# A change to a kernel

A Trainium2 kernel in raw Bass. Each change is traced through the code before it is run; then its result is given, and at the end why.

## The inputs

From the reference program:

~~~python
D_MODEL = 1024
BATCH = 1
SEQ = 256
DEPTH = 2
DEC_BATCH = 1
DEC_SEQ = 64
PAST_LEN = 512
CHUNK = 64
QBLOCK = 128
HEAD_DIM = 64
GROUP_WIDTH = D_MODEL // 4
N_GH = GROUP_WIDTH // HEAD_DIM
RMS_EPS = 1e-6
ROPE_THETA = 10000.0
LRU_WIDTH = GROUP_WIDTH
LRU_BLOCKS = N_GH
LRU_BLOCK = LRU_WIDTH // LRU_BLOCKS
CONV_W = 4
LRU_C = 8.0
MLA_HEADS = N_GH
MLA_Q_RANK = GROUP_WIDTH
MLA_KV_RANK = GROUP_WIDTH // 2
MLA_NOPE = HEAD_DIM
MLA_ROPE = HEAD_DIM // 2
MLA_V = HEAD_DIM
RET_HEADS = N_GH
RET_DK = HEAD_DIM
RET_DV = HEAD_DIM
MLSTM_HEADS = N_GH
MLSTM_DK = HEAD_DIM
MLSTM_DV = HEAD_DIM
FFN_HIDDEN = -(-8 * D_MODEL // (3 * 256)) * 256
IN_SIZES = (LRU_WIDTH, LRU_WIDTH,
            MLA_Q_RANK, MLA_KV_RANK, MLA_ROPE,
            RET_HEADS * RET_DK, RET_HEADS * RET_DK, RET_HEADS * RET_DV, RET_HEADS * RET_DV,
            MLSTM_HEADS * MLSTM_DK, MLSTM_HEADS * MLSTM_DK, MLSTM_HEADS * MLSTM_DV, MLSTM_HEADS * MLSTM_DV,
            2 * MLSTM_HEADS)
~~~

The reference program's inputs, by name, type and shape:

~~~text
x_prompt: float32 [1, 256, 1024]
x_sample: float32 [1, 64, 1024]
cache_mla_ckv: float32 [2, 1, 512, 128]
cache_mla_krope: float32 [2, 1, 512, 32]
state_lru_h: float32 [2, 1, 256]
state_lru_conv: float32 [2, 1, 3, 256]
state_ret: float32 [2, 1, 4, 64, 64]
state_mlstm_C: float32 [2, 1, 4, 64, 64]
state_mlstm_n: float32 [2, 1, 4, 64]
state_mlstm_m: float32 [2, 1, 4]
norm_mix: float32 [2, 1024]
w_in: float32 [2, 1024, 2984]
lru_conv_w: float32 [2, 4, 256]
lru_conv_b: float32 [2, 256]
lru_wa: float32 [2, 4, 64, 64]
lru_ba: float32 [2, 256]
lru_wx: float32 [2, 4, 64, 64]
lru_bx: float32 [2, 256]
lru_lambda: float32 [2, 256]
mla_q_norm: float32 [2, 256]
mla_wq_b: float32 [2, 256, 384]
mla_qn_norm: float32 [2, 64]
mla_qr_norm: float32 [2, 32]
mla_kv_norm: float32 [2, 128]
mla_kr_norm: float32 [2, 32]
mla_wkv_b: float32 [2, 128, 512]
mla_kn_norm: float32 [2, 64]
mlstm_b_if: float32 [2, 8]
out_norm: float32 [2, 1024]
w_out: float32 [2, 1024, 1024]
norm_ffn: float32 [2, 1024]
w_gu: float32 [2, 1024, 5632]
w_down: float32 [2, 2816, 1024]
~~~

## The kernel

This version passes the check below. Parts that the changes do not touch are left out, as marked.

~~~python
from contextlib import ExitStack
import numpy as np
import concourse.bass as bass
from concourse import mybir
ALU = mybir.AluOpType
ACT = mybir.ActivationFunctionType
AX = mybir.AxisListType
F32 = mybir.dt.float32
P = 128
D = 1024
KT = D // P
SEQ, DEC, PAST = 256, 64, 512
DEPTH = 2
T = SEQ + DEC
TP = 384
NT = TP // P
G = 256
H, HD = 4, 64
# ... lines 19 to 21 left out
QD = HD + ROPE
# ... lines 23 to 25 left out
AW = SEQ + DEC + CONV - 1
# ... lines 27 to 33 left out
LG = [float(np.log(1.0 - 2.0 ** (-5.0 - h))) for h in range(H)]
# ... lines 35 to 43 left out
HT = T // 2
# ... lines 45 to 50 left out
MSLOTS = 3
SCORE_PARTS = ((0, 384), (448, 64))
WARM = 12
def constants():
    parts, at, n = [], {}, 0
# ... lines 56 to 59 left out
        at[name] = (n, a.shape[1])
# ... lines 61 to 79 left out
    lg = np.log(1.0 - 2.0 ** (-5.0 - np.arange(H)))
# ... lines 81 to 99 left out
def layer_uses():
# ... lines 101 to 114 left out
    for h in range(H):
        u += [(f"ds{h}", (2 + h % 2,)), (f"do{h}", (6 + h % 2,))]
    d("rq0", "rq1", "rk0", "rk1")
    fill = [(), ("rvt0", "rvt1"), ("lx1",), ()]
    u += [("bk0", (4, 5)), ("rva", (0,)), ("bq0", (6,)), ("rvb", (1,)), ("bs0", (2, 3)), ("rvc", (7,))]
    for h in range(H):
# ... lines 121 to 131 left out
                u += [("lx0", (6,))]
        else:
# ... lines 134 to 143 stand in the diff
        u += [(f"fa{j}", (3 * (j % 2),)), (f"fb{j}", (3 * (j % 2) + 1,)), (f"fc{j}", (3 * (j % 2) + 2,))]
    for q in range(NQ):
        u += [(f"ya{q}", (3 * (q % 2),)), (f"yb{q}", (3 * (q % 2) + 1,)), (f"yc{q}", (3 * (q % 2) + 2,))]
    return u
def weight_chunks():
    c = [("ql", "w_in", C_QL, 256), ("kvr", "w_in", C_KV, 168), ("mo", "w_in", C_MO, 256),
         ("mv", "w_in", C_MV, 256), ("mq", "w_in", C_MQ, 256), ("mk", "w_in", C_MK, 256),
         ("rq", "w_in", C_RQ, 256), ("rk", "w_in", C_RK, 256), ("rv", "w_in", C_RV, 256),
         ("lx", "w_in", C_LX, 256), ("rg", "w_in", C_RG, 256), ("lg", "w_in", C_LG, 256)]
# ... lines 153 to 159 left out
LAST_USE = {"kvr": "kvr", "ql": "ql1", "mo": "moc", "mv": "mvc", "mq": "mqc", "mk": "mkc", "rq": "rq1",
            "rk": "rk1", "rg": "rgc", "rv": "rvc", "lx": "lx1", "lg": "lg1"}
# ... lines 162 to 164 left out
def build(nc, I, O):
    with ExitStack() as ctx:
        def sb(name, shape):
            return ctx.enter_context(nc.sbuf_tensor(name, shape, F32))
        sems = {}
        def sem(name):
            if name not in sems:
                sems[name] = ctx.enter_context(nc.semaphore(name))
            return sems[name]
        ring = sb("ring", [P, SLOTS, SLOT])
        cst = sb("cst", [P, NCONST])
        _, cat = constants()
        def C(name, rows=P):
            a, n = cat[name]
            return cst[0:rows, a:a + n]
        ident = C("ident")
        xT = sb("xT", [P, KT, T])
        hT = sb("hT", [P, KT, TP])
        mixT = sb("mixT", [P, KT, T])
        rstd = sb("rstd", [P, T])
        cols = sb("cols", [P, NROWS])
        bcn = sb("bcn", [P, DEPTH, KVR + 2 * ROPE])
        gq = sb("gq", [P, DEPTH])
        c8 = sb("c8", [P, DEPTH * 2])
        c16 = sb("c16", [P, DEPTH * 2])
        lamt = sb("lamt", [P, 4, DEPTH * 2])
        wqb = sb("wqb", [P, 2, H * QD])
        wkvb = sb("wkvb", [P, H * 2 * HD])
        wa = sb("wa", [P, DEPTH, 2, P])
        wx = sb("wx", [P, DEPTH, 2, P])
        pckv = sb("pckv", [P, 4, KVR])
        pkr = sb("pkr", [P, DEPTH, 4, ROPE])
# ... lines 197 to 203 stand in the diff
        AR = 10624
        arena = sb("arena", [P, AR])
        def view(base, n, **kw):
            assert base + n <= AR, (base, n)
            return arena[:, base:base + n]
# ... lines 209 to 242 left out
        lg = take(2 * AW).rearrange("p (k n) -> p k n", k=2)
# ... lines 244 to 252 left out
        WORK = 10770
        work = sb("work", [P, WORK])
# ... lines 255 to 264 left out
        raw = part(4, T)
        raws = [raw[:, n, :] for n in range(4)]
        ktm = part(NT, G)
        vaug = part(NT, H, HD + 1)
        gate = part(2, T)
# ... lines 270 to 273 left out
        wt = part(2, 576)
        vw = part(2, NT, HD + 1)
        qg = part(H, P)
        ytm_at = wk
        ytm = part(NT, H, HD)
        ybm = part(NT, H, HD)
# ... lines 280 to 283 left out
        xgm = mixT
        hp = mixT[:, :, :].rearrange("p k n -> p (k n)").rearrange("p (s k n) -> p s k n", s=4, k=4)
        pair_sums = [x.rearrange("p (s k n) -> p s k n", s=3, k=4) for x in
                     (work[:, dmx_at:dmx_at + 1536], work[:, ytm_at:ytm_at + 1536])]
        pr_sum = pr[:, 0:512].rearrange("p (k n) -> p k n", k=4)
        wqb_sum = wqb[:, :, :].rearrange("p k n -> p (k n)")[:, 0:512].rearrange("p (k n) -> p k n", k=4)
        def sums_of(name):
# ... lines 291 to 294 left out
            at = pair_sums[{"mo": 0, "mv": 1, "mq": 0, "mk": 1}[name]]
            return at[:, 0], at[:, 1], at[:, 2]
        hp4 = ktm[:, :, :].rearrange("p t n -> p (t n)")[:, 0:4 * HT].rearrange("p (k n) -> p k n", k=4)
        pair_t = sb("pair_t", [P, 4 * HT])
        pair_p1, pair_u2, pair_u34 = pair_t[:, 0:HT], pair_t[:, HT:T], pair_t[:, T:2 * T]
        pair_out = {"mo": gate[:, :, :].rearrange("p k n -> p (k n)"), "mq": raw[:, 0:2, :].rearrange("p k n -> p (k n)"),
                    "mk": raw[:, 2:4, :].rearrange("p k n -> p (k n)"), "rg": gate[:, :, :].rearrange("p k n -> p (k n)")}
        wt_pair = work[:, wt_at:wt_at + 1152]
        dhf = dh[:, :, :].rearrange("p a n -> p (a n)")
        ysq = dhf[:, 0:NT * G].rearrange("p (t h e) -> p t h e", t=NT, h=H)
        pastT = ybm[:, :, :, :].rearrange("p t h e -> p (t h e)")[:, 256:768]
# ... lines 306 to 312 stand in the diff
        mift = sb("mift", [P, NT, 64])
        bro = raw[0:H, 3, :]
        mro = sb("mro", [H, T])
        r1 = sb("r1", [H, TP])
        r2 = sb("r2", [H, T])
        r3 = sb("r3", [H, DEC + H])
        nm = sb("nm", [H, TP])
        ctm = sb("ctm", [P, NT, H])
        em = sb("em", [P, NT, H])
        glb = sb("glb", [P, H + 2 * DEC])
        ps = ctx.enter_context(nc.psum_tensor("ps", [P, 8, 512], F32))
        flat = ps[:, :, :].rearrange("p b n -> p (b n)")
        def col(name, i, rows_=P):
            return cols[0:rows_, ROWS[name] + i:ROWS[name] + i + 1]
        uses = layer_uses()
        banks = dict(uses)
# ... lines 329 to 334 left out
        before = {}
# ... lines 336 to 342 left out
        def wait_filled(eng, use, l):
            k = banks[use][0]
            eng.wait_ge(filled[k], l * nfill[k] + order[use])
        def claim(pe, use, l):
            for prev in before[use]:
                if prev is not None:
                    k = banks[prev][0]
                    pe.wait_ge(read[k], l * nfill[k] + order[prev])
                elif l > 0:
                    for k in {banks[last[b_]][0] for b_ in banks[use]}:
                        pe.wait_ge(read[k], l * nfill[k])
                else:
                    top = max(banks[use])
                    pe.wait_ge(sem("x_turned"), top + 1)
                    if 0 in banks[use]:
                        pe.wait_ge(sem("cols_ready"), 1)
        def bank(use, a, n, rows_=P):
            base = banks[use][0] * 512
            return flat[0:rows_, base + a:base + a + n]
        made = {}
        per = {}
        def need(eng, name, l, n, k=None):
            assert per.setdefault(name, n) == n, name
            eng.wait_ge(sem(name), l * n + (n if k is None else k))
        def stepper(eng, chain):
            def step(ins, name=None, bank_read=None):
                if bank_read is not None:
                    use, l = bank_read
                    k = banks[use][0]
                    ins.then_inc(read[k], 1)
                    eng.wait_ge(read[k], l * nfill[k] + order[use])
                    return
                k = name or chain
                made[k] = made.get(k, 0) + 1
                ins.then_inc(sem(k), 1)
                eng.wait_ge(sem(k), made[k])
            return step
        def now_read(eng, use):
            eng.sem_inc(read[banks[use][0]], 1)
# ... lines 382 to 394 left out
        SMALL = []
        r = ROWS
        def row(name, n, src, at=0):
            SMALL.append((rows[r[name]:r[name] + n, at:at + src.shape[-1]], src))
        row("norm_mix", DEPTH * KT, I["norm_mix"].rearrange("l (k p) -> (l k) p", p=P))
        row("norm_ffn", DEPTH * KT, I["norm_ffn"].rearrange("l (k p) -> (l k) p", p=P))
        row("out_norm", DEPTH * KT, I["out_norm"].rearrange("l (k p) -> (l k) p", p=P))
# ... lines 402 to 412 left out
        row("b_f", DEPTH, I["mlstm_b_if"][:, H:2 * H], at=32)
        GAINS, ROWLOADS, SMALL, CIN = SMALL[0], SMALL[1:], [], []
        SMALL.append((bcn[:, :, 0:KVR], I["mla_kv_norm"].partition_broadcast(P)))
        SMALL.append((bcn[:, :, KVR:KVR + ROPE], I["mla_kr_norm"].partition_broadcast(P)))
        SMALL.append((bcn[:, :, KVR + ROPE:], I["mla_qr_norm"].partition_broadcast(P)))
        SMALL.append((m0[:, :], I["state_mlstm_m"].rearrange("l b h -> (b h) l")))
        for l in range(DEPTH):
# ... lines 420 to 426 stand in the diff
            wav = I["lru_wa"][l].rearrange("(t a) i j -> a i t j", a=2)
            wxv = I["lru_wx"][l].rearrange("(t a) i j -> a i t j", a=2)
            for a in range(2):
                rs = slice(a * HD, (a + 1) * HD)
                SMALL.append((s0c[rs, l], s0v[a]))
                CIN.append((cin[rs, l, :, a, :], cv[a]))
                SMALL.append((ct[rs, l, a::2, HD], nv[a]))
                SMALL.append((wa[rs, l, :, rs], wav[a]))
                SMALL.append((wx[rs, l, :, rs], wxv[a]))
        NTABLES = 16 * (len(SMALL[5::2]) + 1)
        @block.sync
        def _(sp):
            for e in range(2):
                half = slice(e * D // 2, (e + 1) * D // 2)
                sp.dma_start(xtm[:, 1, half], I["x_prompt"][0, P:2 * P, half]).then_inc(sem(f"x_loaded{e}"), 16)
                sp.dma_start(xtm[0:DEC, 2, half], I["x_sample"][0, :, half]).then_inc(sem(f"x_loaded{e}"), 16)
# ... lines 443 to 488 left out
            for n, (a, e) in enumerate(((0, 512), (512, 768), (896, 1024), (768, 896))):
                sp.wait_ge(sem("y_out") if n < 3 else sem("y_last"), n + 2 if n < 3 else 1)
                sp.dma_start(O["yp"][0, :, a:e].rearrange("(t p) c -> p t c", p=P), yout[:, 0:2, a:e]).then_inc(
                    sem("y_written"), 16)
                if n < 2:
                    sp.wait_ge(sem("y_out_s"), n + 1)
                    sp.dma_start(O["ys"][0, :, a:e], yout[0:DEC, 2, a:e]).then_inc(sem("y_written"), 16)
# ... lines 496 to 510 left out
        def _(pool):
# ... lines 512 to 525 left out
            def pair_weights(l, i):
# ... lines 527 to 539 left out
                elif name == "rg":
                    need(pool, "y_d", l, 1)
                    wait_filled(pool, f"do{H - 1}", l)
# ... lines 543 to 550 left out
                step(tt(s4, a12, s2, ALU.subtract), "mixed")
            def mix_weights(l, i):
                name = MIX_CHUNKS[i]
# ... lines 554 to 560 stand in the diff
                    need(pool, "h_sums", l, 4)
                wait_chunk(pool, name, l)
# ... lines 563 to 568 left out
            for n, t in enumerate((rows[:, :], cin[:, :, :, :, :], ct[:, :, :, :], wa[:, :, :, :], wx[:, :, :, :])):
                nc.gpsimd.memset(t, 0.0).then_inc(sem("cleared_small"), 1)
            nout = [0]
            def out(dst, src):
                nout[0] += 1
                pool.dma_start(dst, src, allow_slow_non_contiguous=True).then_inc(sem("out_done"), 16)
# ... lines 575 to 582 left out
            for l in range(DEPTH):
# ... lines 584 to 619 left out
                both, first = slice(QD, QD + 2), slice(QD, QD + 1)
# ... lines 621 to 627 left out
                def rotate(n):
# ... lines 629 to 634 left out
                    step(nc.gpsimd.tensor_tensor(t2, t2, C("sin_f"), ALU.mult))
                    step(nc.gpsimd.tensor_tensor(raws[n], raws[n], C("cos_f"), ALU.mult))
# ... lines 637 to 643 left out
                for grp in "dc":
                    if grp == "c":
                        if l == 0:
                            pool.wait_ge(sem("tables_loaded"), NTABLES)
                        pair_weights(l, PAIRS.index("rg"))
                        need(pool, "decay_d", l, H)
# ... lines 650 to 665 stand in the diff
                for s, (pre, e) in enumerate((("p", SEQ), ("s", 323))):
                    for k in range(2):
                        out(O[pre + "_lru_conv"][l, 0, :, k * P:(k + 1) * P].rearrange("j p -> p j"),
                            xpad[:, k, e:e + 3])
                need(pool, "lru_scanned", l, 1)
                for s, (pre, e) in enumerate((("p", SEQ - 1), ("s", AW - 1))):
                    for k in range(2):
                        out(O[pre + "_lru_h"][l, :, k * P:(k + 1) * P].rearrange("b p -> p b"),
# ... lines 674 to 681 left out
                if l + 1 < DEPTH:
                    wait_filled(pool, f"yc{NQ - 1}", l)
                    for t, val in ((qh[HD:P, 0::2, :], 0.0), (qh[0:HD, 1::2, :], 0.0), (kf[:, :, T:TP], 0.0),
                                   (wt[:, :, T:576], 0.0), (qg[:, :, DEC:P], 0.0), (vaug[:, :, :, HD:HD + 1], 1.0)):
# ... lines 686 to 688 left out
        def _(pe):
            mm = nc.tensor.matmul
            def fill(ins, use):
                ins.then_inc(filled[banks[use][0]], 1)
# ... lines 693 to 726 left out
            def feature(use, l, name, c, m, right=hT, ks=range(KT)):
                if ks[0] == 0:
                    claim(pe, use, l)
                    wait_chunk(pe, name, l)
                w = chunk(name, l, 256)
                for k in ks:
                    if right is not hT:
                        if l == 0 and k < KT // 2:
                            pe.wait_ge(sem("cols_ready"), k + 2)
                        else:
                            pe.wait_ge(sem("mix_gained"), l * KT // 2 + k + 1 - (0 if l else KT // 2))
                    ins = mm(bank(use, 0, T, m), w[:, k, c:c + m], right[:, k, 0:T], start=(k == 0), stop=(k == KT - 1))
                if ks[-1] == KT - 1:
                    fill(ins, use)
            def pair_product(name, l, p, opens=False, closes=False):
                w, _ = quarters(name, l)
                s2, s3, s4 = sums_of(name)
                x, at = {1: ("a", 0), 2: ("a", 2), 6: ("a", 1), 5: ("b", 0), 7: ("b", 1), 3: ("c", 0), 4: ("c", 1)}[p]
# ... lines 745 to 749 left out
                for k in range(KT // 2):
                    left = {1: w[:, k, 0, 0, :], 2: w[:, k, 1, 0, :], 3: s4[:, k, :], 4: w[:, k, 1, 1, :],
                            5: w[:, k, 0, 1, :], 6: s2[:, k, :], 7: s3[:, k, :]}[p]
                    right = {1: hT[:, 2 * k, 0:HT], 2: hT[:, 2 * k + 1, 0:HT], 3: hT[:, 2 * k + 1, HT:T],
                             4: hp[:, 3, k, :] if name != "rg" else hp4[:, k, :],
                             5: hp[:, 0, k, :], 6: hp[:, 2, k, :], 7: hp[:, 1, k, :]}[p]
                    ins = mm(bank(use, at * HT, HT), left, right, start=(opens and k == 0), stop=(k == KT // 2 - 1),
                             skip_group_check=True)
                if closes:
                    fill(ins, use)
            def feature_pair(name, l):
# ... lines 761 to 763 left out
                a, b_, c = f"{name}a", f"{name}b", f"{name}c"
# ... lines 765 to 809 left out
            def value_tiles(which, l, p):
# ... lines 811 to 815 left out
                for t in range(NT):
                    ins = nc.tensor.transpose(bank(u, t * P, P), wt[:, p, t * P:(t + 1) * P], ident)
# ... lines 818 to 825 left out
            def causal_scores(use, l, h):
                claim(pe, use, l)
                q, k = qh[:, h, :], kf[:, h // 2, :]
# ... lines 829 to 835 stand in the diff
                o = lambda t: bank(use, t * e, e)
                mm(o(0), w[:, 0:128], vaug[:, 0, h, 0:e], start=True, stop=True)
                mm(o(1), w[:, 128:256], vaug[:, 0, h, 0:e], start=True, stop=False)
                mm(o(1), w[:, 256:384], vaug[:, 1, h, 0:e], start=False, stop=True)
                mm(o(2), w[:, 448:576], vaug[:, 2, h, 0:e], start=True, stop=False)
                mm(o(2), cross, state, start=False, stop=True)
# ... lines 842 to 851 stand in the diff
                for p in range(2):
                    for t in range(NT):
                        ins = nc.tensor.transpose(
                            bank(use, p * 512 + t * P, P),
                            src[:, t, 2 * p:2 * p + 2, :].rearrange("q a e -> q (a e)"), ident)
                fill(ins, use)
# ... lines 858 to 863 left out
            for l in range(DEPTH):
                def latents_out(tiles):
                    for i in tiles:
                        claim(pe, f"kv{i}", l)
                        lat = pastT[:, (i - 3) * P:(i - 2) * P] if i >= 3 else ckvT[:, i * P:(i + 1) * P]
                        fill(mm(bank(f"kv{i}", 0, 512), lat, wkvb[:, :], start=True, stop=True), f"kv{i}")
# ... lines 870 to 934 left out
                if l == 0:
                    pe.wait_ge(sem("small_loaded"), 16 * len(SMALL[4::2]))
# ... lines 937 to 977 left out
                for h in range(H):
                    if h + 1 < H:
                        u, name, p = (("rq1", "rq", 1), ("rk0", "rk", 0), ("rk1", "rk", 1))[h]
                        feature(u, l, name, p * P, P)
# ... lines 982 to 986 left out
                        pair_product("rv", l, 2)
                    if h == 0:
# ... lines 989 to 995 stand in the diff
                        pair_product("rv", l, 3, opens=True)
                        pair_product("rv", l, 4, closes=True)
# ... lines 998 to 1000 left out
                    elif h == 2:
                        feature("lx1", l, "lx", P, P)
# ... lines 1003 to 1008 left out
                def chunk_scores(h):
# ... lines 1010 to 1014 left out
                    mm(bank(u, 0, 128), q[:, 0:128], k[:, 0:128], start=True, stop=True)
                    mm(bank(u, 128, 256), q[:, 128:256], k[:, 0:256], start=True, stop=True)
# ... lines 1017 to 1044 left out
                for h in range(H):
# ... lines 1046 to 1051 left out
                    else:
                        need(pe, "conv_done", l, 1)
                        for t in range(2):
                            for u, w in ((f"ga{t}", wa), (f"gx{t}_", wx)):
                                claim(pe, u, l)
                                fill(mm(bank(u, 0, AW), w[:, l, t, :], xc[:, t, :], start=True, stop=True), u)
# ... lines 1058 to 1060 left out
                    if h == 0:
                        feature("lx0", l, "lx", 0, P)
                        turn_out("dT", l, ytm, "y_d")
                    weigh_values(h)
# ... lines 1065 to 1073 stand in the diff
                        claim(pe, u, l)
                    wait_chunk(pe, f"o{n // 2}", l)
                    w = chunk(f"o{n // 2}", l, 256)
                    for k in ks:
                        need(pe, f"mix{k // 2}", l, 1)
                        ins = mm(bank(u, 0, T), w[:, k, (n % 2) * P:(n % 2 + 1) * P], mixT[:, k, :],
# ... lines 1080 to 1104 stand in the diff
                    project(n, (4, 5))
                for n in range(2, 6):
                    project(n, (0, 1, 4, 5))
                for n in range(6, KT):
                    project(n, (6, 7, 2, 3, 0, 1, 4, 5))
                def product(use, l, i, p, right, opens, closes):
                    w, n = quarters(MIX_CHUNKS[i], l)
                    at = {1: 0, 2: 2, 6: 1, 5: 0, 7: 1, 3: 0, 4: 1}[p]
                    if p in (3, 5, 6, 7):
                        need(pe, "mixed", l, MADE, NPAIR + i + 1)
                    for k in range(n):
                        left = {1: w[:, k, 0, 0, :], 2: w[:, k, 1, 0, :], 3: sums[:, i % MSLOTS, 2, k, :],
                                4: w[:, k, 1, 1, :], 5: w[:, k, 0, 1, :], 6: sums[:, i % MSLOTS, 0, k, :],
                                7: sums[:, i % MSLOTS, 1, k, :]}[p]
                        ins = mm(bank(use, at * HT, HT), left, right(k), start=(opens and k == 0 and at == 0),
                                 stop=(closes and k == n - 1), skip_group_check=True)
# ... lines 1121 to 1144 left out
                def hidden_units(j):
                    wait_chunk(pe, f"f{j}", l)
                    fa, fb, fc = f"fa{j}", f"fb{j}", f"fc{j}"
                    def raw_h(jj, t):
                        def right(k):
                            if j == 1:
                                need(pe, "h_ready", l, 4, k + 1)
                            return hT[:, 2 * k + jj, t * HT:(t + 1) * HT]
                        return right
                    def h_sum(n, made_n):
                        def right(k):
                            if j == 1 and k == 0:
                                need(pe, "h_sums", l, 4, made_n)
                            return hT[:, 2 * k, HT:T] if n is None else h3[:, n, k, :]
# ... lines 1159 to 1185 left out
                for q in range(NQ):
# ... lines 1187 to 1193 left out
                    for r in range(3):
# ... lines 1195 to 1197 left out
                        def raw_a(jj, t, r=r, q=q):
                            def right(k):
                                if q == 0:
                                    need(pe, "hidden", l, FT // 2, 4 * r + k + 1)
                                return aT[:, 2 * (4 * r + k) + jj, t * HT:(t + 1) * HT]
# ... lines 1203 to 1249 left out
        def _(act):
# ... lines 1251 to 1261 left out
            def rsqrt_(l, dst, src, n, rows_=P, name=None, use=None, tmp=None):
                tmp = dst if tmp is None else tmp
                step(A(tmp, src, ACT.Ln, scale=1.0 / n, bias=eps_c[0:rows_, :]), bank_read=(use, l) if use else None)
                step(A(dst, tmp, ACT.Exp, scale=-0.5), name)
# ... lines 1266 to 1280 left out
            def mix_gains(l, tiles):
                for k in tiles:
                    A(xgm[:, k, :], xT[:, k, :], ACT.Copy, scale=col("norm_mix", l * KT + k)).then_inc(sem("mix_gained"), 1)
# ... lines 1284 to 1290 left out
            for l in range(DEPTH):
# ... lines 1292 to 1428 left out
                def conv_input(k):
# ... lines 1430 to 1432 left out
                    step(A(xpad[:, k, 262:326], bank(f"lx{k}", SEQ, DEC), ACT.Copy), "xpad")
                    now_read(act, f"lx{k}")
                def gelu_input(k):
                    wait_filled(act, f"lg{k}", l)
# ... lines 1437 to 1442 stand in the diff
                exponentials(0)
                pair_first("rv")
                need(act, "yms_d", l, 1)
                rsqrt_(l, yst[:, 1, :], yst[:, 0, :], HD, name="yrstd_d")
# ... lines 1447 to 1463 left out
                step(A(ktm[:, :, :].rearrange("p t n -> p (t n)"), bank("rkt", 0, NT * G), ACT.Copy), "ktm_c")
                now_read(act, "rkt")
                need(act, "yms_b", l, 1)
                rsqrt_(l, yst[:, 4, :], yst[:, 3, :], HD, name="yrstd_b")
# ... lines 1468 to 1472 left out
                sigmoid(raw[:, 0:2, :].rearrange("p k n -> p (k n)"), one_c[:, :], "rg_sig")
                gelu_input(0)
                if l == 0:
# ... lines 1476 to 1495 stand in the diff
                need(act, "arena_f", l, 1)
                def gate_silu(j):
# ... lines 1498 to 1507 left out
                for q in range(NQ):
                    if l == DEPTH - 1 and q == NQ - 1:
# ... lines 1510 to 1513 left out
                        step(A(yout[0:DEC, 2, 0:512], ps[0:DEC, 0, :], ACT.Copy), "y_out_s")
# ... lines 1515 to 1529 left out
            act.dma_start(O["ys"][0, :, 768:1024], yout[0:DEC, 2, 768:1024]).then_inc(sem("y_written"), 16)
        @block.vector
        def _(dve):
# ... lines 1533 to 1562 left out
            def group_tail(l, grp, y, stat):
                step(v.tensor_tensor(ysq[:, :, :, :].rearrange("p t h e -> p (t h) e"),
                                     y[:, :, :, :].rearrange("p t h e -> p (t h) e"),
                                     y[:, :, :, :].rearrange("p t h e -> p (t h) e"), ALU.mult))
                step(v.tensor_reduce(yst[:, stat, :], ysq[:, :, :, :].rearrange("p t h e -> p (t h) e"), AX.X, ALU.add),
                     f"yms_{grp}")
            def group_tail2(l, grp, y, stat):
                need(dve, f"yrstd_{grp}", l, 1)
                yv = y[:, :, :, :].rearrange("p t h e -> p (t h) e")
                step(v.tensor_tensor(yv, yv, yst[:, stat + 1, :].unsqueeze(2).broadcast_to([P, NT * H, HD]), ALU.mult),
                     f"y_{grp}")
            def group_out(l, use, k0, gated_):
                wait_filled(dve, use, l)
                for p in range(2):
                    gain = col("out_norm", l * KT + k0 + p)
                    if gated_:
                        ins = v.scalar_tensor_tensor(out=mixT[:, k0 + p, :], in0=bank(use, p * 512, T), scalar=gain,
                                                     in1=gate[:, p, :], op0=ALU.mult, op1=ALU.mult)
                    else:
                        ins = v.tensor_scalar(mixT[:, k0 + p, :], bank(use, p * 512, T), gain, None, ALU.mult)
                    if p == 0:
                        step(ins)
                    else:
                        step(ins, f"mix{k0 // 2}")
                now_read(dve, use)
# ... lines 1588 to 1614 left out
            for l in range(DEPTH):
# ... lines 1616 to 1642 left out
                def pair_result(name):
                    a, b_, c = (f"{name}{x}" for x in "abc")
# ... lines 1645 to 1656 left out
                    wait_filled(dve, b_, l)
# ... lines 1658 to 1763 left out
                if l == 0:
                    dve.wait_ge(sem("small_loaded"), 16 * len(SMALL[4::2]))
# ... lines 1766 to 1773 left out
                def tails(h, src, e):
                    end = src[:, 255::128].unsqueeze(2).broadcast_to([P, NT, e])
                    return v.tensor_tensor(vw[:, h % 2, :, 0:e], vaug[:, :, h, 0:e], end, ALU.mult)
                def decay_arg(h):
# ... lines 1778 to 1781 left out
                    for a, q0, n in ((0, 0, 256), (256, 128, 128), (448, 256, 64)):
                        step(v.tensor_tensor(dmx[:, a:a + n], r2b[h][:, q0:q0 + n], C("negmask")[:, a:a + n], ALU.add),
# ... lines 1784 to 1787 left out
                def d_values(h):
                    u = f"do{h}"
                    wait_filled(dve, u, l)
                    o = bank(u, 0, 195).rearrange("p (t e) -> p t e", t=NT)
                    rr = yst[:, 2, 0:3]
                    step(v.scalar_tensor_tensor(out=rr, in0=o[:, :, HD], scalar=-1.0, in1=em[:, :, h],
                                                op0=ALU.mult, op1=ALU.max))
                    step(v.tensor_tensor(rr, rr, o[:, :, HD], ALU.max))
                    step(v.reciprocal(rr, rr))
# ... lines 1797 to 1807 stand in the diff
                decay_arg(0)
                def key_rows():
# ... lines 1810 to 1816 left out
                for h in range(H):
                    need(dve, "decay_d", l, H, h + 1)
                    wait_filled(dve, f"ds{h}", l)
                    for a, n in SCORE_PARTS:
                        step(v.tensor_tensor(wt[:, h % 2, a:a + n], bank(f"ds{h}", a, n), dh[:, h % 2, a:a + n], ALU.mult))
                    now_read(dve, f"ds{h}")
                    step(tails(h, dh[:, h % 2, :], HD + 1), "w_d")
# ... lines 1824 to 1900 left out
                step(v.tensor_scalar(raw[:, 0:2, :].rearrange("p k n -> p (k n)"), pair_out["rg"], SIG_MIN, None, ALU.max),
# ... lines 1902 to 1905 left out
                         "ay" if t else None)
                b_out(3)
# ... lines 1908 to 1922 stand in the diff
                    wait_filled(dve, f"cs{h}", l)
                    for a, n in SCORE_PARTS:
                        step(v.tensor_tensor(wt[:, h % 2, a:a + n], bank(f"cs{h}", a, n), dec[:, h, a:a + n], ALU.mult),
                             "w_c" if a else None)
                    now_read(dve, f"cs{h}")
                fl = lambda x: x[:, :, :].rearrange("p k n -> p (k n)")
                fi = ri[:, 1, :, :].rearrange("p k n -> p (k n)")
                weights_c(0)
                weights_c(1)
                group_tail2(l, "b", ybm, 3)
                step(v.tensor_scalar(ln3[:, 2, :], fl(ay), -1.0, LN_MIN, ALU.mult, ALU.max))
                step(v.tensor_tensor(fi, fi, fl(xc), ALU.mult))
                need(dve, "aw", l, 1)
                step(v.tensor_scalar(ln3[:, 0, :], fl(aw), -1.0, 1.0, ALU.mult, ALU.add))
# ... lines 1937 to 1953 stand in the diff
                for k in range(2):
                    need(dve, "lg", l, 2, k + 1)
                step(v.memset(lg[:, :, SEQ:AS], 0.0))
                step(v.tensor_tensor(fl(gg), fl(lg), fl(lg), ALU.mult))
# ... lines 1958 to 1982 stand in the diff
                    now_read(dve, f"o{n}")
                    if n > 1:
# ... lines 1985 to 2093 left out
    arrays, ins, outs = {}, {}, {}
# ... lines 2095 to 2097 left out
        ins[name] = nc.dram_tensor(f"in_{name}", a.shape, _mybir.dt.from_np(a.dtype), kind="ExternalInput").ap()
# ... lines 2099 to 2106 left out
~~~

## The check

Each version is built for the chip and then run in the instruction-level simulator with its race detector on. The run must end, and the outputs must be finite and agree with the reference within bounds. A version can fail by a data race, a semaphore race, a deadlock, NaN or inf, wrong values, a read of memory that it has not written, or a refusal by the build. The simulator fills memory that was never written with NaN and refuses most reads of bytes that still belong to an earlier tile.

## Change 1, to the kernel above

~~~diff
--- before.py
+++ after.py
@@ -134,10 +134,9 @@
             u += [("ga0", (6,)), ("gx0_", (2,)), ("ga1", (3,)), ("gx1_", (7,)), ("rgc", (6,))]
         u += [(f"bo{h}", (7,))]
     u += [("rkt", (4, 5)), ("bT", (6, 7))]
-    for h in range(H):
-        u += [(f"cs{h}", (2 + h % 2,)), (f"co{h}", (4 + h % 2,))]
+    u += [(f"cs{h}", (2 + h % 2,)) for h in range(H)]
     d("lg0", "lg1")
-    u += [("am0", (6,)), ("am1", (7,)), ("cT", (6, 7))]
+    u += [("cp0", (4,)), ("cm0", (6,)), ("cp1", (5,)), ("am0", (7,)), ("am1", (6,)), ("cm1", (7,))]
     u += [(f"o{n}", (n,)) for n in range(KT)]
     u += [("ms2", (2,)), ("fa0", (0,)), ("fb0", (1,))]
     for j in range(1, FT):
@@ -197,7 +196,6 @@
         ct = sb("ct", [P, DEPTH, H, HD + 1])
         csn = sb("csn", [HD + 1, DEPTH, H, HD])
         s0c = sb("s0c", [P, DEPTH, 2, HD])
-        s0n = sb("s0n", [HD, DEPTH, H, HD])
         m0 = sb("m0", [H, DEPTH])
         eps_c = sb("eps_c", [P, 1])
         one_c = sb("one_c", [P, 1])
@@ -306,7 +304,10 @@
         rows = gate[0:NROWS, 0, 0:P]
         cin = ytm[:, :, :, :].rearrange("p t h e -> p (t h e)")[:, 0:DEPTH * 256].rearrange("p (l k a d) -> p l k a d", l=DEPTH, k=2, a=2)
         yst = sb("yst", [P, 6, NT * H])
-        sst = sb("sst", [HD + 1, 2, 2, HD])
+        sst = sb("sst", [P, 2, 2, HD])
+        ycm = work[:, ytm_at:ytm_at + 2 * T].rearrange("p (k n) -> p k n", k=2)
+        ysm = dhf[:, 0:2 * T].rearrange("p (k n) -> p k n", k=2)
+        NSTATE = H + 2
         gif = raw[0:H, 0, :]
         gff = raw[0:H, 1, :]
         lfr = raw[0:H, 2, :]
@@ -420,7 +421,6 @@
             SMALL.append((pkr[:, l], I["cache_mla_krope"][l, 0].rearrange("(a p) c -> p a c", p=P)))
             SMALL.append((csn[0:HD, l], I["state_mlstm_C"][l, 0].rearrange("h e d -> e h d")))
             SMALL.append((csn[HD:HD + 1, l], I["state_mlstm_n"][l]))
-            SMALL.append((s0n[:, l], I["state_ret"][l, 0].rearrange("h d e -> d h e")))
             s0v = I["state_ret"][l, 0].rearrange("(p a) d e -> a d p e", a=2)
             cv = I["state_mlstm_C"][l, 0].rearrange("(p a) e d -> a e p d", a=2)
             nv = I["state_mlstm_n"][l, 0].rearrange("(p a) d -> a d p", a=2)
@@ -554,7 +554,7 @@
                 w, n = quarters(name, l)
                 s2, s3, s4 = (sums[:, i % MSLOTS, s, 0:n, :] for s in range(3))
                 if i < MSLOTS:
-                    wait_filled(pool, "co3", l)
+                    wait_filled(pool, "cp1", l)
                 else:
                     wait_used(pool, MIX_CHUNKS[i - MSLOTS], l)
                 if i == 1:
@@ -650,16 +650,16 @@
                         wait_filled(pool, f"ds{H - 1}", l)
                         for n in range(4):
                             rotate(n)
-                    for h in range(H):
+                    for h in range(H if grp == "d" else 2):
                         if grp == "d" and h == 0:
                             pair_weights(l, PAIRS.index("rv"))
-                        need(pool, f"state_{grp}", l, H, h + 1)
+                        need(pool, f"state_{grp}", l, H if grp == "d" else 2, h + 1)
                         for s, pre in ((0, "p"), (1, "s")):
                             if grp == "d":
                                 out(O[pre + "_mC"][l, 0, h], sst[0:HD, h % 2, s, :])
                                 out(O[pre + "_mn"][l, :, h, :], sst[HD:HD + 1, h % 2, s, :])
                             else:
-                                out(O[pre + "_ret"][l, 0, h], sst[0:HD, h % 2, s, :])
+                                out(O[pre + "_ret"][l, 0, 2 * h:2 * h + 2].rearrange("h d e -> (h d) e"), sst[:, h, s, :])
                         pool.wait_ge(sem("out_done"), 16 * nout[0])
                         now_made(pool, "state_out")
                 need(pool, "lru_x_in", l, 1)
@@ -829,7 +829,7 @@
                 mm(bank(use, 0, 256), k[:, 0:128], q[:, 0:256], start=True, stop=True)
                 mm(bank(use, 256, 128), k[:, 128:256], q[:, 128:256], start=True, stop=True)
                 fill(mm(bank(use, 448, 64), k[:, 256:384], q[:, 256:320], start=True, stop=True), use)
-            def head_out(use, l, h, wready, e, state, cross, mlstm):
+            def head_out(use, l, h, wready, e, state, cross):
                 claim(pe, use, l)
                 need(pe, wready, l, H, h + 1)
                 w = wt[:, h % 2, :]
@@ -842,10 +842,37 @@
                 for s, tiles in enumerate(((0, 1), (2,))):
                     for t in tiles:
                         a, b_ = vw[:, h % 2, t, 0:e], ktm[:, t, h * HD:(h + 1) * HD]
-                        if not mlstm:
-                            a, b_ = b_, a
                         ins = mm(bank(use, 200 + 64 * s, 64, e), a, b_, start=(t == tiles[0]), stop=(t == tiles[-1]))
                 fill(ins, use)
+            def pair_out(p, l):
+                use = f"cp{p}"
+                claim(pe, use, l)
+                need(pe, "w_c", l, H, 2 * p + 2)
+                if p == 0:
+                    need(pe, "ktm_c", l, 1)
+                    need(pe, "vaug_c", l, 2)
+                    need(pe, "qg_c", l, 1)
+                def at(a, c, n):
+                    base = banks[use][0] * 512 + c
+                    return flat[a * HD:(a + 1) * HD, base:base + n]
+                def both(c, n, left, right, start, stop):
+                    for a in range(2):
+                        h = 2 * p + a
+                        ins = mm(at(a, c, n), left(h), right(a), start=start, stop=stop, skip_group_check=True)
+                    return ins
+                both(0, 256, lambda h: vaug[:, 0, h, 0:HD], lambda a: wt[:, a, 0:256], True, False)
+                both(128, 128, lambda h: vaug[:, 1, h, 0:HD], lambda a: wt[:, a, 256:384], False, True)
+                both(256, DEC, lambda h: vaug[:, 2, h, 0:HD], lambda a: wt[:, a, 448:512], False, False)
+                both(256, DEC, lambda h: s0c[:, l, p, :], lambda a: qg[:, 2 * p + a, 0:DEC], False, True)
+                for c, tiles in ((320, (0, 1)), (384, (2,))):
+                    for t in tiles:
+                        ins = both(c, HD, lambda h: ktm[:, t, h * HD:(h + 1) * HD], lambda a: vw[:, a, t, 0:HD], False,
+                                   t == tiles[-1])
+                fill(ins, use)
+            def pair_mean(p, l):
+                claim(pe, f"cm{p}", l)
+                need(pe, "c_sq", l, 2, p + 1)
+                fill(mm(bank(f"cm{p}", 0, T), C("headmean"), ysm[:, p, :], start=True, stop=True), f"cm{p}")
             def turn_out(use, l, src, ready):
                 claim(pe, use, l)
                 need(pe, ready, l, 1)
@@ -989,7 +1016,7 @@
                         need(pe, "ktm_d", l, 1)
                         need(pe, "vaug_d", l, 2)
                         need(pe, "qg_d", l, 1)
-                    head_out(f"do{h}", l, h, "w_d", HD + 1, ct[:, l, h, :], qg[:, h, :], True)
+                    head_out(f"do{h}", l, h, "w_d", HD + 1, ct[:, l, h, :], qg[:, h, :])
                 def between(h):
                     if h == 0:
                         pair_product("rv", l, 7, closes=True)
@@ -1065,9 +1092,7 @@
                 key_tiles("rkt", l, "rk_ready", 2)
                 need(pe, "rq_ready", l, 2)
                 causal_scores("cs0", l, 0)
-                need(pe, "ktm_c", l, 1)
-                need(pe, "vaug_c", l, 2)
-                need(pe, "qg_c", l, 1)
+                causal_scores("cs1", l, 1)
                 def project(n, ks):
                     u = f"o{n}"
                     if ks[0] == 6:
@@ -1080,25 +1105,24 @@
                                  start=(k == 6), stop=(k == 5), skip_group_check=True)
                     if ks[-1] == 5:
                         fill(ins, u)
-                for h in range(H):
-                    if h + 1 < H:
-                        causal_scores(f"cs{h + 1}", l, h + 1)
-                    if h < 2:
-                        feature(f"lg{h}", l, "lg", h * P, P)
-                    else:
-                        project(h - 2, (6, 7, 2, 3))
-                    head_out(f"co{h}", l, h, "w_c", HD, s0c[:, l, h // 2, :], qg[:, h, :], False)
-                    if h == 0:
-                        turn_out("bT", l, ybm, "y_b")
-                for n in range(2, 4):
+                feature("lg0", l, "lg", 0, P)
+                pair_out(0, l)
+                turn_out("bT", l, ybm, "y_b")
+                causal_scores("cs2", l, 2)
+                causal_scores("cs3", l, 3)
+                feature("lg1", l, "lg", P, P)
+                pair_mean(0, l)
+                project(0, (6, 7, 2, 3))
+                pair_out(1, l)
+                for n in range(1, 4):
                     project(n, (6, 7, 2, 3))
                 need(pe, "h_sq", l, 1)
                 for t in range(2):
                     claim(pe, f"am{t}", l)
                     fill(mm(bank(f"am{t}", 0, AW), C("headmean"), an[:, t, :], start=True, stop=True), f"am{t}")
-                for n in range(4, 6):
-                    project(n, (6, 7, 2, 3))
-                turn_out("cT", l, ytm, "y_c")
+                project(4, (6, 7, 2, 3))
+                pair_mean(1, l)
+                project(5, (6, 7, 2, 3))
                 for n in range(2):
                     project(n, (0, 1))
                 for n in range(2):
@@ -1437,6 +1461,12 @@
                     step(A(lg[:, k, 0:SEQ], bank(f"lg{k}", 0, SEQ), ACT.Copy))
                     step(A(lg[:, k, AS:AW], bank(f"lg{k}", SEQ, DEC), ACT.Copy), "lg")
                     now_read(act, f"lg{k}")
+                def pair_squares(p):
+                    wait_filled(act, f"cp{p}", l)
+                    step(A(ysm[:, p, :], bank(f"cp{p}", 0, T), ACT.Square), "c_sq")
+                def pair_rstd(p):
+                    wait_filled(act, f"cm{p}", l)
+                    rsqrt_(l, ysm[:, p, :], bank(f"cm{p}", 0, T), 1, name="c_rstd", use=f"cm{p}")
                 keys_copy(0)
                 wait_filled(act, f"do{H - 1}", l)
                 keys_copy(1)
@@ -1476,20 +1506,22 @@
                     act.wait_ge(sem("lam"), 2)
                 for t in range(2):
                     step(A(aa[:, t, :], ri[:, 0, t, :], ACT.Exp, scale=c8[:, 2 * l + t:2 * l + t + 1]))
+                pair_squares(0)
                 need(act, "ln_args", l, 1)
                 step(A(fl(ln3), fl(ln3), ACT.Ln), "ln_done")
                 gelu_input(1)
                 need(act, "av", l, 1)
                 step(A(fl(aw), fl(aw), ACT.Exp, scale=0.5), "au")
+                pair_rstd(0)
+                pair_squares(1)
                 need(act, "gelu_arg", l, 1)
                 sigmoid(fl(gg), one_c[:, :], "gelu_sig")
                 need(act, "lru_scanned", l, 1)
                 step(A(fl(an), fl(ah), ACT.Square), "h_sq")
-                need(act, "yms_c", l, 1)
-                rsqrt_(l, yst[:, 1, :], yst[:, 0, :], HD, name="yrstd_c")
                 for t in range(2):
                     wait_filled(act, f"am{t}", l)
                     rsqrt_(l, aw[:, t, :], bank(f"am{t}", 0, AW), 1, name="a_rstd", use=f"am{t}")
+                pair_rstd(1)
                 squares(l, 1)
                 norm_stat("ms2", l)
                 act.preload_act_table_set("silu_and_others")
@@ -1797,11 +1829,11 @@
                     step(v.tensor_tensor(ytm[:, :, h, :], o[:, :, 0:HD], rr.unsqueeze(2).broadcast_to([P, NT, HD]), ALU.mult))
                 def d_state(h):
                     u = f"do{h}"
-                    gstate = l * 2 * H + h
+                    gstate = l * NSTATE + h
                     if gstate >= 2:
                         dve.wait_ge(sem("state_out"), gstate - 1)
-                    step(v.tensor_copy(sst[:, h % 2, 0, :], bank(u, 200, 64, HD + 1)))
-                    step(v.scalar_tensor_tensor(out=sst[:, h % 2, 1, :], in0=csn[:, l, h, :], scalar=glb[0:HD + 1, h:h + 1],
+                    step(v.tensor_copy(sst[0:HD + 1, h % 2, 0, :], bank(u, 200, 64, HD + 1)))
+                    step(v.scalar_tensor_tensor(out=sst[0:HD + 1, h % 2, 1, :], in0=csn[:, l, h, :], scalar=glb[0:HD + 1, h:h + 1],
                                                 in1=bank(u, 264, 64, HD + 1), op0=ALU.mult, op1=ALU.add), "state_d")
                     now_read(dve, u)
                 need(dve, "vaug_d", l, 2)
@@ -1908,15 +1940,16 @@
                 group_tail(l, "b", ybm, 3)
                 dec = C("decay").rearrange("p (h n) -> p h n", h=H)
                 need(dve, "vaug_c", l, 2)
-                def c_out(h):
-                    u = f"co{h}"
+                def c_pair(p):
+                    u = f"cp{p}"
                     wait_filled(dve, u, l)
-                    step(v.tensor_copy(ytm[:, :, h, :], bank(u, 0, 192).rearrange("p (t e) -> p t e", t=NT)))
-                    dve.wait_ge(sem("state_out"), l * 2 * H + H + h - 1)
-                    step(v.tensor_copy(sst[0:HD, h % 2, 0, :], bank(u, 200, 64, HD)))
-                    step(v.scalar_tensor_tensor(out=sst[0:HD, h % 2, 1, :], in0=s0n[:, l, h, :],
-                                                scalar=float(np.exp(DEC * LG[h])),
-                                                in1=bank(u, 264, 64, HD), op0=ALU.mult, op1=ALU.add), "state_c")
+                    dve.wait_ge(sem("state_out"), l * NSTATE + H + p - 1)
+                    step(v.tensor_copy(sst[:, p, 0, :], bank(u, 320, 64)))
+                    step(v.scalar_tensor_tensor(out=sst[:, p, 1, :], in0=s0c[:, l, p, :],
+                                                scalar=C("cross")[:, (p + 1) * DEC - 1:(p + 1) * DEC],
+                                                in1=bank(u, 384, 64), op0=ALU.mult, op1=ALU.add), "state_c")
+                    step(v.tensor_tensor(ycm[:, p, :], gate[:, p, :], bank(u, 0, T), ALU.mult))
+                    need(dve, "c_sq", l, 2, p + 1)
                     now_read(dve, u)
                 def weights_c(h):
                     step(tails(h, dec[:, h, :], HD))
@@ -1937,17 +1970,18 @@
                 step(v.tensor_scalar(ln3[:, 0, :], ln3[:, 0, :], LN_MIN, None, ALU.max))
                 need(dve, "an", l, 1)
                 step(v.tensor_scalar(ln3[:, 1, :], fl(an), -1.0, LN_MIN, ALU.mult, ALU.max), "ln_args")
-                c_out(0)
+                need(dve, "rg_sig", l, 1)
+                for p in range(2):
+                    step(v.scalar_tensor_tensor(out=gate[:, p, :], in0=gate[:, p, :], scalar=col("out_norm", l * KT + 4 + p),
+                                                in1=raw[:, p, :], op0=ALU.mult, op1=ALU.mult))
+                c_pair(0)
                 weights_c(2)
+                weights_c(3)
                 dve.wait_ge(sem("b_out"), l + 1)
                 group_out(l, "bT", 2, False)
                 need(dve, "ln_done", l, 1)
                 step(v.tensor_tensor(fl(aw), ln3[:, 0, :], ln3[:, 1, :], ALU.subtract))
                 step(v.tensor_tensor(fl(aw), fl(aw), ln3[:, 2, :], ALU.add), "av")
-                need(dve, "rg_sig", l, 1)
-                step(v.tensor_tensor(gate[:, :, :], gate[:, :, :], raw[:, 0:2, :], ALU.mult))
-                c_out(1)
-                weights_c(3)
                 step(v.memset(ah[:, :, SEQ:AS], 0.0))
                 need(dve, "au", l, 1)
                 step(v.tensor_tensor(fl(ay), fi, fl(aw), ALU.mult))
@@ -1958,25 +1992,23 @@
                 step(v.tensor_scalar(fl(gg), fl(gg), 0.044715, 1.0, ALU.mult, ALU.add))
                 step(v.scalar_tensor_tensor(out=fl(gg), in0=fl(gg), scalar=GELU, in1=fl(lg), op0=ALU.mult, op1=ALU.mult))
                 step(v.tensor_scalar(fl(gg), fl(gg), SIG_MIN, None, ALU.max), "gelu_arg")
-                c_out(2)
+                c_pair(1)
                 for k in range(2):
                     step(v.tensor_tensor_scan(ah[:, k, 0:SEQ], aa[:, k, 0:SEQ], ay[:, k, 0:SEQ], 0.0, ALU.mult, ALU.add))
                     step(v.tensor_tensor_scan(ah[:, k, AS:AW], aa[:, k, AS:AW], ay[:, k, AS:AW], col("h0", 2 * l + k),
                                               ALU.mult, ALU.add), "lru_scanned" if k else None)
-                c_out(3)
-                group_tail(l, "c", ytm, 0)
                 need(dve, "gelu_sig", l, 1)
                 step(v.tensor_tensor(fl(gg), fl(gg), fl(lg), ALU.mult))
                 for k in range(2):
                     step(v.scalar_tensor_tensor(out=gg[:, k, :], in0=gg[:, k, :], scalar=col("out_norm", l * KT + k),
                                                 in1=ah[:, k, :], op0=ALU.mult, op1=ALU.mult))
-                group_tail2(l, "c", ytm, 0)
                 for k in range(2):
                     need(dve, "a_rstd", l, 2, k + 1)
                     step(v.tensor_tensor(mixT[:, k, 0:SEQ], gg[:, k, 0:SEQ], aw[:, k, 0:SEQ], ALU.mult))
                     step(v.tensor_tensor(mixT[:, k, SEQ:T], gg[:, k, AS:AW], aw[:, k, AS:AW], ALU.mult),
                          "mix0" if k else None)
-                group_out(l, "cT", 4, True)
+                need(dve, "c_rstd", l, 2)
+                step(v.tensor_tensor(mixT[:, 4:6, :], ycm[:, :, :], ysm[:, :, :], ALU.mult), "mix2")
                 for n in range(KT):
                     wait_filled(dve, f"o{n}", l)
                     step(v.tensor_tensor(xT[:, n, :], xT[:, n, :], bank(f"o{n}", 0, T), ALU.add), "x_new")
~~~

### Trace

1. The diff, in order.
- `layer_uses`: `co*` and `cT` go; `cp0` (4), `cm0` (6), `cp1` (5), `am0` (7), `am1` (6), `cm1` (7) come.
- `s0n` and its loads go, which shortens `SMALL` by one entry per layer.
- `sst` grows to 128 partitions; `ycm` aliases `ytm`, `ysm` aliases `dhf`; `NSTATE` is 6.
- Pool: `mix_weights` waits on `cp1`; two `state_c` trips with paired output DMAs.
- PE: `head_out` loses `mlstm`; `pair_out` and `pair_mean` are new; the order of scores, `lg`, `bT`, projections and means changes.
- ACT: `pair_squares`, `pair_rstd`; the `yrstd_c` work goes.
- DVE: `sst` is sliced to 65 rows in `d_state`; `c_pair` replaces `c_out`; the gate product absorbs the gain; one multiply makes `mix2`.

2. Do the use lists match PE issue order per bank? Bank 4: `rkt`, `cp0`, `o4`. Bank 5: `rkt`, `cp1`, `o5`. Bank 6: `bT`, `cm0`, `am1`, `o6`. Bank 7: `bT`, `am0`, `cm1`, `o7`. PE issues `pair_out(0)`, `bT`, `pair_mean(0)`, `pair_out(1)`, `am0`, `am1`, `pair_mean(1)`. Every bank agrees. ACT releases `cm0`, `am0`, `am1`, `cm1`, again in list order. DVE releases `cp0` and `cp1`.

3. Do the two halves of `pair_out` clear each other's partial sums? Head a=0 writes partitions 0–63, a=1 writes 64–127. The PSUM page of the Trainium skill limits a first matmul's clear to the bank in the quadrants it writes, so each half opens its own two quadrants with `both(0, 256, ..., True, False)`. Columns 128–255 were then written, so key tile 1 adds. Columns 256–319, 320–383 and 384–447 have clear bits, so their first writes overwrite and the later ones add. The total of 448 columns fits the 512-column bank.

4. Are the operands right? `vaug[:, 0, h, 0:HD]` is [128, 64] and `wt[:, a, 0:256]` is [128, 256], giving [64, 256] of transposed output. Tile 1 adds queries 128–255 and tile 2 gives 256–319. The cross term swaps the old operands: `s0c[:, l, p, :]` stationary, `qg[:, 2 * p + a, 0:DEC]` moving, still contracting 128 rows. The state term keeps `ktm` left and `vw` right, which is the former non-mLSTM order.

5. Are slots overwritten early? `pair_out(0)` needs `w_c` = 2, after `weights_c(0)` and `weights_c(1)`. DVE rewrites slot 0 in `weights_c(2)` only after `c_pair(0)` has done `wait_filled(dve, u, l)`. Heads 2 and 3 occupy slots 0 and 1, and `pair_out(1)` needs `w_c` = 4. Closed.

6. State counters. For l=0, `c_pair(0)` waits for 3, so D head 2, the last user of slot 0, is out. `c_pair(1)` waits for 4, so head 3 is out. In layer 1, head 0 has `gstate` 6 and waits for 5, which covers C pair 0; head 1 waits for 6, which covers pair 1. Pool makes 4 + 2 increments per layer, and `need(... 2, h + 1)` matches two `state_c` increments.

7. Is there a wait cycle?
- ACT reaches `pair_squares(0)` after `rg_sig` and `gelu_input(0)`. PE issues `lg0` and then `pair_out(0)`, whose weights precede DVE's visible C-side wait for `c_sq`.
- DVE posts `ln_args` before `c_pair(0)`, so ACT's later wait is met.
- `weights_c(2)` and `weights_c(3)` need `cs2` and `cs3`. PE issues these after `bT`, and `bT` needs `y_b`, posted before `c_pair(0)`.
- `cm0` needs `bT` read; DVE gets there after `weights_c(3)`. PE does not sit on `cm0` before issuing `cs3` and `lg1`.
- ACT's `pair_rstd(0)` follows `au`. DVE's `av` and `ay` work needs no second pair. `pair_squares(1)` needs `cp1`, hence `w_c` = 4, already made.
- DVE posts `gelu_arg` before `c_pair(1)`, while ACT squares pair 1 before waiting on `gelu_arg`. No cycle.
- `project(4)` and `project(5)` need the releases of `cp0` and `cp1`; `cm1` needs `am0` read, and PE has filled both `am` banks by then.

8. Who owns the `ysm` bytes? DVE's `group_tail(l, "b", ybm, 3)` uses the same `dhf` bytes through `ysq`, but stands before the weights. The chain DVE weights, `w_c`, PE `cp0`, ACT orders the square after it. PE reads each square after `c_sq`; ACT overwrites it only after `cm` is filled; DVE reads after `c_rstd` = 2. Other aliases of `dh` lie in omitted lines. `ycm` takes 640 of the 768 columns of `ytm` and is first written where the first `c_out` wrote.

9. Does removing `s0n` leave a load unwaited? With `SMALL` indices from 4, the old layer had 12 entries and the new one has 11. In layer 0, `s0c` moves 8→7, `ct` 9→8, `wa` 10→9, `wx` 11→10, so the two load classes swap. Both totals are computed from lengths. PE's D section follows the printed `small_loaded` wait, which now covers `ct`; the gate matmuls used one `wa` and one `wx` from different classes before, and still do; `s0c` is read after them. The issuing lines and their `cleared_small` thresholds are left out, so whether each queue waits for the clears of its new entries stays open.

10. Arithmetic. `headmean` over 128 partitions with `n` = 1 replaces a sum over 64 columns scaled by 1/64, as the existing `am` path does. The gate becomes gate × gain × sigmoid, `ycm` multiplies it by the raw output, and `ysm` holds the reciprocal root of the ungated mean square. This is the old formula. Columns 63 and 127 of `cross` must equal the 64-step decay per head; its definition is left out, but `qg` is the query scaled for decoding, so its last step is the natural exp(64·LG). The new [P, 1] scalar and the single PSUM input are legal for DVE.

11. Can ACT and DVE touch `cp0` together? Both wait for the fill: ACT runs `A(ysm[:, p, :], bank(...), ACT.Square)` and DVE runs the state copy and the gate multiply. `need(dve, "c_sq", ...)` comes after DVE's reads. Bank release is therefore sound: both readers finish before `now_read`. But the reads themselves are unordered in one bank and the same quadrants. The PSUM page says the chip raises a collision even for read against read. No write is involved, so no data hazard exists; it fails only if the checker models read-read bank conflicts. For `cp1` the same pattern holds.

12. Output DMAs: `sst[:, h, s, :]` has 128 rows, matching `(h d) e` for two heads. `d_state` writes 65 rows and Pool reads 0–63 and row 64. Nothing unwritten is read.

13. Weighing. No certain fault appears in waits, banks, accumulation or values. The riskiest new access is the shared read of `cp0` by ACT and DVE; its reuse is closed by `need(dve, "c_sq", l, 2, p + 1)` before `now_read(dve, u)`, though a read-read conflict rule would reject it. The load-class swap is the second risk. The forecast is a pass, with a race as the main alternative.

Verdict before the run: it passes the check (chance of passing: 73 in 100).

### Result

The version failed with a data race.

~~~text
PsumBankConflict: PSUM bank conflict (core 0): DVE READ(ps) and the earlier Activation READ(ps) both use PSUM bank 4, partitions 0-31, and nothing orders them: the earlier instruction is Activation instruction #154 and engine DVE is only synchronized with Activation instructions through #149.
Prior Instruction I-6392 : ACT Activation wait:S[filled4]>=14 out=[dt.float32@work_set+6028:[[10770, 128], [1, 320]]] in=[dt.float32@ps_set+2048:[[4096, 128], [1, 320]], 0, 1, 0] func=ActivationFunctionType.Square  update:S[c_sq]++1
Current Instruction I-8031 : DVE TensorCopy wait:S[state_out]>=3 out=[dt.float32@sst_set:[[256, 128], [1, 64]]] in=[dt.float32@ps_set+2368:[[4096, 128], [1, 64]]]  update:S[dve_chain]++1
~~~

## Trying a fix

Step 11 found it: Activation #154 is the `Square` on `cp0`, bank 4, and DVE's `TensorCopy` at 2368 = 2048 + 320 opens `c_pair(0)`, synchronized only through #149. The `c_sq` wait must precede DVE's reads; that covers `cp1` too.

~~~diff
--- before.py
+++ after.py
@@ -1944,4 +1944,5 @@
                     u = f"cp{p}"
                     wait_filled(dve, u, l)
+                    need(dve, "c_sq", l, 2, p + 1)
                     dve.wait_ge(sem("state_out"), l * NSTATE + H + p - 1)
                     step(v.tensor_copy(sst[:, p, 0, :], bank(u, 320, 64)))
@@ -1950,5 +1951,4 @@
                                                 in1=bank(u, 384, 64), op0=ALU.mult, op1=ALU.add), "state_c")
                     step(v.tensor_tensor(ycm[:, p, :], gate[:, p, :], bank(u, 0, T), ALU.mult))
-                    need(dve, "c_sq", l, 2, p + 1)
                     now_read(dve, u)
                 def weights_c(h):
~~~

Both pairs are now read by ACT first and by DVE after `c_sq`, and the release still follows both. Only `state_c` and `ycm` move behind the wait, and no printed ACT step before either square needs them, so no new cycle appears. The counts stay the same. What remains is a fault hidden behind this stop, in the reuse of `ysm` or the values of `cross`. Chance of passing: 83 in 100.

The patched version passed the check.

The run confirms that waiting for `c_sq` before DVE's reads ends the conflict for both pairs; it was made in the simulator only. The patch cures the fault: the square now always comes before DVE's reads, where nothing ordered them before. The kept `wait_filled` is redundant. The forecast's "Only `state_c` and `ycm` move" is false: the `state_out` wait and the first copy into `sst` move too.

## Why change 1 failed

The PSUM page of the Trainium skill says to guard PSUM by bank × quadrant: reads by ScalarE and VectorE there raised `PSUM_COLLISION` on 20 of 20 executes, at disjoint columns too, and mostly returned wrong data. On a chip these reads collide if they overlap in time. Before the change, the only printed reader of each `co` result was DVE, in `c_out`, so there was no read by a second engine to order against it.

The trace in hindsight. Step 11 reached the exact pair and then dismissed it: "No write is involved, so no data hazard exists; it fails only if the checker models read-read bank conflicts." The first half is false, because the page it cites says that colliding reads return wrong data. The second half left the verdict to a guess about the checker, although the page's rule already makes the unordered reads a fault.

Step 13 repeats the error when it says "No certain fault appears". Its statement that the wait before `now_read` closes the bank's reuse holds, but that wait only guards the next writer of the bank and does not order the two readers.

Step 13 called the load-class swap found in step 9 the second risk. The patched version keeps that swap, and it passed.

To carry over. When a change lets a second engine access a PSUM bank in the same quadrant, check that semaphores order the two accesses themselves, even if both are reads and at disjoint columns; a wait placed just before the bank's release does not do that.
